# A change to a kernel

A Trainium2 kernel in raw Bass. Each change is traced through the code before it is run; then its result is given, and at the end why.

## The inputs

From the reference program:

~~~python
D_MODEL = 1024
BATCH = 1
SEQ = 256
DEPTH = 2
BRANCH_WIDTH = 512
N_BRANCHES = 3
HEAD_DIM = 64
NSA_HEADS = BRANCH_WIDTH // HEAD_DIM
NSA_KV_GROUPS = 2
NSA_GROUP = NSA_HEADS // NSA_KV_GROUPS
NSA_WIDTH = NSA_HEADS * HEAD_DIM
CMP_LEN = 32
CMP_STRIDE = 16
SLC_BLOCK = 64
SLC_TOPN = 16
WINDOW = 512
CMP_HIDDEN = 256
Q_BLOCK = 128
CONV_WIDTH = BRANCH_WIDTH
CONV_K = 3
RET_HEADS = 4
RET_HEAD_DIM = BRANCH_WIDTH // RET_HEADS
RET_WIDTH = RET_HEADS * RET_HEAD_DIM
RET_CHUNK = 128
ROPE_BASE = 10000.0
D_FF = 3584
N_EXPERTS = 8
TOP_K = 2
N_DENSE = (DEPTH + 1) // 2
N_MOE = DEPTH // 2
LN_EPS = 1e-5
ALPHA = (2.0 * DEPTH) ** 0.25
BETA = (8.0 * DEPTH) ** -0.25
SPLIT_SIZES = (NSA_WIDTH, 6 * NSA_KV_GROUPS * HEAD_DIM, 3 * NSA_HEADS,
               CONV_WIDTH, CONV_WIDTH, CONV_WIDTH,
               RET_WIDTH, RET_WIDTH, RET_WIDTH, RET_WIDTH,
               N_BRANCHES * D_MODEL)
IN_COLS = sum(SPLIT_SIZES)
_drawn_inputs = setup_inputs
def setup_inputs(seed: int = 0) -> dict:
    key = jax.random.key(seed)
    ks = jax.random.split(key, 24)
    f32 = jnp.float32
    def nrm(k, shape, scale):
        return jax.random.normal(k, shape, f32) * scale
    L = DEPTH
    return {
        "x": nrm(ks[0], (BATCH, SEQ, D_MODEL), 1.0),
        "w_in": nrm(ks[1], (L, D_MODEL, IN_COLS), D_MODEL ** -0.5),
        "cmp_pos": nrm(ks[2], (L, 2, CMP_LEN, HEAD_DIM), 0.1),
        "cmp_w1": nrm(ks[3], (L, 2, CMP_LEN * HEAD_DIM, CMP_HIDDEN), (CMP_LEN * HEAD_DIM) ** -0.5),
        "cmp_b1": nrm(ks[4], (L, 2, CMP_HIDDEN), 0.01),
        "cmp_w2": nrm(ks[5], (L, 2, CMP_HIDDEN, HEAD_DIM), CMP_HIDDEN ** -0.5),
        "cmp_b2": nrm(ks[6], (L, 2, HEAD_DIM), 0.01),
        "conv_w": nrm(ks[7], (L, CONV_K, CONV_WIDTH), CONV_K ** -0.5),
        "ret_gn_g": 1.0 + nrm(ks[8], (L, RET_WIDTH), 0.01),
        "ret_gn_b": nrm(ks[9], (L, RET_WIDTH), 0.01),
        "w_br": nrm(ks[10], (L, N_BRANCHES, BRANCH_WIDTH, D_MODEL), BETA * BRANCH_WIDTH ** -0.5),
        "w_out": nrm(ks[11], (L, D_MODEL, D_MODEL), BETA * D_MODEL ** -0.5),
        "ln1_g": 1.0 + nrm(ks[12], (L, D_MODEL), 0.01),
        "ln1_b": nrm(ks[13], (L, D_MODEL), 0.01),
        "ln2_g": 1.0 + nrm(ks[14], (L, D_MODEL), 0.01),
        "ln2_b": nrm(ks[15], (L, D_MODEL), 0.01),
        "ffn_gate": nrm(ks[16], (N_DENSE, D_MODEL, D_FF), D_MODEL ** -0.5),
        "ffn_up": nrm(ks[17], (N_DENSE, D_MODEL, D_FF), D_MODEL ** -0.5),
        "ffn_down": nrm(ks[18], (N_DENSE, D_FF, D_MODEL), BETA * D_FF ** -0.5),
        "moe_router": nrm(ks[19], (N_MOE, D_MODEL, N_EXPERTS), D_MODEL ** -0.5),
        "moe_gate": nrm(ks[20], (N_MOE, N_EXPERTS, D_MODEL, D_FF), D_MODEL ** -0.5),
        "moe_up": nrm(ks[21], (N_MOE, N_EXPERTS, D_MODEL, D_FF), D_MODEL ** -0.5),
        "moe_down": nrm(ks[22], (N_MOE, N_EXPERTS, D_FF, D_MODEL), BETA * D_FF ** -0.5),
    }
def setup_inputs(seed=0):
    import zlib
    import numpy as np
    out = dict(_drawn_inputs(seed))
    spreads = {}
    factors = {'cmp_pos': 8.0,
     'cmp_b1': 41.564,
     'cmp_b2': 37.054,
     'ret_gn_g': 34.754,
     'ret_gn_b': 33.178,
     'ln1_g': 2.925,
     'ln2_g': 3.163,
     'ln2_b': 2.989,
     'ln1_b': 4.248}
    for name, (base, spread) in spreads.items():
        noise = np.random.default_rng([zlib.crc32(name.encode()), seed]).standard_normal(out[name].shape)
        drawn = base * np.exp(spread * noise) if base else spread * noise
        out[name] = __import__('jax').numpy.asarray(drawn.astype(out[name].dtype))
    for name, factor in factors.items():
        out[name] = (out[name] * factor).astype(out[name].dtype)
    return out
~~~

## The kernel

This version passes the check below. Parts that the changes do not touch are left out, as marked.

~~~python
from contextlib import ExitStack
import numpy as np
import concourse.bass as bass
from concourse import mybir
F32 = mybir.dt.float32
F32R = mybir.dt.float32r
BF16 = mybir.dt.bfloat16
I32 = mybir.dt.int32
U32 = mybir.dt.uint32
ALU = mybir.AluOpType
ACT = mybir.ActivationFunctionType
AX_X = mybir.AxisListType.X
P = 128
D = 1024
T = 256
TT = T // P
L = 2
DK = D // P
WB = 512
DH = 64
NH = WB // DH
NG = 2
NR = NH // NG
CL, CS = 32, 16
NC = T // CS - 1
CH = 256
# ... lines 27 to 30 left out
NE = 8
NX = (2 * T) // (P + 1)
NI = NE + NX
EPS = 1e-5
ALPHA = (2.0 * L) ** 0.25
# ... lines 36 to 38 left out
MIX = 46
FFN = 6 * NB
LAYER = MIX + FFN
MOE0 = LAYER + MIX
# ... lines 43 to 47 left out
SB = 2
TB = 4
YB = 6
MB = 7
ZS, ZN = 82, NG * NC + 1
NORM_BANKS = (0, 1, 6, 7)
SCATTER = (YB, MB, TB, TB + 1)
# ... lines 55 to 65 left out
COMPRESS = (2, 4, 6, 8)
STEP0 = 10
RET0 = STEP0 + 2 * NS + 1
GROUP_ENDS = [j for j, s in enumerate(STEPS) if s[0] == "full" and s[3] == 1]
BRANCH0 = 24
OUT0 = 42
FIRST_BRANCH, MID_BRANCH, LAST_BRANCH = 0, 1, 2
# ... lines 73 to 80 stand in the diff
S_POS, S_B1, S_W2K, S_W2V, S_B2K, S_CONV, S_GNG, S_GNB, S_B2V = 0, 256, 260, 516, 644, 645, 657, 661, 665
S_W = S_B2V + DH
def unit_count(u, who):
# ... lines 84 to 86 left out
class Chain:
    def __init__(self, eng, sem):
        self.eng, self.sem, self.n = eng, sem, 0
    def mark(self, ins):
        ins.then_inc(self.sem, 1)
        self.n = self.n + 1
    def wait(self):
        self.eng.wait_ge(self.sem, self.n)
    def link(self, ins):
        self.mark(ins)
        self.wait()
def trunk(nc, wstream, x, consts, constb, small, ln, router, out):
    with ExitStack() as ctx:
        def sb(name, shape, dt=F32):
            return ctx.enter_context(nc.sbuf_tensor(name, shape, dt))
        def sem(name):
            return ctx.enter_context(nc.semaphore(name))
# ... lines 104 to 106 left out
        xT_hi = sb("xT_hi", [P, DK, T], F32R)
        xT_lo = sb("xT_lo", [P, DK, T], F32R)
        act_hi = sb("act_hi", [P, DK, T], F32R)
        act_lo = sb("act_lo", [P, DK, T], F32R)
        wr2 = sb("wr2", [P, DK, 2 * NE], F32R)
        X = sb("X", [P, TT, D])
# ... lines 113 to 124 left out
        rg = sb("rg", [P, 4, T])
# ... lines 126 to 135 left out
        cst = sb("cst", [P, C_W])
# ... lines 137 to 143 left out
        route = sb("route", [P, 640])
        slots = sb("slots", [P, TT, NI + 1])
        wts = sb("wts", [P, TT, NI + 1])
        table = sb("table", [1, 16], I32)
# ... lines 148 to 153 left out
        PS = ctx.enter_context(nc.psum_tensor("PS", [P, 8, 512], F32))
# ... lines 155 to 159 left out
        iota8 = cst[:, C_IOTA8:C_IOTA8 + NE]
        tri8 = cst[:, C_TRI8:C_TRI8 + NE * NE].rearrange("p (a b) -> p a b", a=NE)
# ... lines 162 to 165 left out
        before = cb[:, B_LT:B_LT + P]
# ... lines 167 to 178 left out
        y_hi = act_hi[:, :, :].rearrange("p a t -> p (a t)")[:, 512:512 + D]
        y_lo = act_lo[:, :, :].rearrange("p a t -> p (a t)")[:, 512:512 + D]
# ... lines 181 to 183 left out
        backT = act_hi[:, :, :].rearrange("p a t -> p (a t)")[:, 512 + D:512 + D + T]
        acc = merged[:, :, :].rearrange("p a t -> p (a t)").rearrange("p (t d) -> p t d", t=TT)
        xe_hi = xT_hi[:, :, 0:P]
        xe_lo = xT_lo[:, :, 0:P]
        hT_hi = act_hi[:, :, :].rearrange("p a t -> p (a t)")[:, 0:512]
        hT_lo = act_lo[:, :, :].rearrange("p a t -> p (a t)")[:, 0:512]
# ... lines 190 to 197 stand in the diff
        sub_used = sem("sub_used")
        half_unit = sem("half_unit")
        act_free, dve_free = sem("act_free"), sem("dve_free")
        const_in, lnp_in, wr_in, out_dma = (sem(n) for n in ("const_in", "lnp_in", "wr_in", "out_dma"))
        const_rdy = sem("const_rdy")
        id_in, pos_in = sem("id_in"), sem("pos_in")
        x_in = [sem(f"x_in{t}") for t in range(TT)]
        part_in = [sem(f"part_in{c}") for c in range(3)]
        norm_rdy, norm_ps, xT_hi_rdy, xT_rdy = (sem(n) for n in ("norm_rdy", "norm_ps", "xT_hi_rdy", "xT_rdy"))
        z_hi_rdy, vt_ps, v_rdy = sem("z_hi_rdy"), sem("vt_ps"), sem("v_rdy")
        hid_rdy, ht_ps, hbias_rdy, hidT_rdy, w2_ps, kc_rdy = (
            sem(n) for n in ("hid_rdy", "ht_ps", "hbias_rdy", "hidT_rdy", "w2_ps", "kc_rdy"))
        s_ps, max_rdy, exp_rdy, prob_rdy, pt_ps, ptA_rdy, ptD_rdy, av_ps, yA_hi, yA_lo = (
            sem(n) for n in ("s_ps", "max_rdy", "exp_rdy", "prob_rdy", "pt_ps", "ptA_rdy", "ptD_rdy", "av_ps",
                             "yA_hi", "yA_lo"))
        yB_hi, yB_lo = sem("yB_hi"), sem("yB_lo")
        rs_ps, inn_rdy, ra_ps, gvar_rdy, gstd_rdy, on_rdy, rt_ps, tanh_rdy, yC_rdy, yC_hi, yC_lo = (
            sem(n) for n in ("rs_ps", "inn_rdy", "ra_ps", "gvar_rdy", "gstd_rdy", "on_rdy",
                             "rt_ps", "tanh_rdy", "yC_rdy", "yC_hi", "yC_lo"))
        rot_rdy = sem("rot_rdy")
        m_rdy, m_hi, m_lo = sem("m_rdy"), sem("m_hi"), sem("m_lo")
# ... lines 219 to 226 stand in the diff
        rows_ps, rows_rdy, rows_out, rows_in = (sem(n) for n in ("rows_ps", "rows_rdy", "rows_out", "rows_in"))
        esilu_rdy, ehid_rdy, et_ps, ehT_hi, ehT_rdy, y_hi_rdy, y_rdy, scat_ps, acc_rdy = (
            sem(n) for n in ("esilu_rdy", "ehid_rdy", "et_ps", "ehT_hi", "ehT_rdy", "y_hi_rdy", "y_rdy", "scat_ps", "acc_rdy"))
        act_chain, dve_chain = sem("act_chain"), sem("dve_chain")
        block = ctx.enter_context(nc.Block())
        @block.sync
        def _(sp):
            sp.dma_start(ident, consts[:, C_ID:C_ID + P]).then_inc(id_in, 16)
            for t in range(TT):
                sp.dma_start(X[:, t, :], x[t * P:(t + 1) * P, :]).then_inc(x_in[t], 16)
            for c in range(4):
                at = slice(c * SUB // 4, (c + 1) * SUB // 4)
                sp.dma_start(raw[:, 0, at], wstream[0][:, at]).then_inc(landed[0] if c == 3 else part_in[c], 16)
            for t in range(1, RAW):
                sp.dma_start(raw[:, t], wstream[t]).then_inc(landed[t], 16)
                if t == 2:
                    sp.dma_start(sm[:, 0, 0:S_B1], small[0][:, 0:S_B1]).then_inc(pos_in, 16)
                if t == 3:
                    sp.dma_start(cst[:, P:C_W], consts[:, P:C_W]).then_inc(const_in, 16)
                    sp.dma_start(cstf, constb).then_inc(const_in, 16)
                    sp.dma_start(sm[:, 0, S_B1:S_W], small[0][:, S_B1:S_W]).then_inc(const_in, 16)
                    sp.dma_start(sm[:, 1, :], small[1]).then_inc(const_in, 16)
            rest = NSUBS - RAW
            def load(slot, src, index):
                sp.wait_ge(lo_done, index - RAW + 1)
                sp.dma_start(raw[:, slot], src).then_inc(landed[slot], 16)
            with sp.Fori(0, rest // RAW) as i:
                for c in range(RAW):
                    t = i * RAW + (RAW + c)
# ... lines 256 to 262 stand in the diff
                    e = sp.value_load(table[0:1, bass.ds(i, 1)], min_val=0, max_val=NE - 1)
                    with sp.Fori(0, FFN // RAW) as b:
                        for c in range(RAW):
                            t = e * FFN + b * RAW + (MOE0 + c)
# ... lines 267 to 271 left out
        def _(pe):
# ... lines 273 to 289 left out
            def first_unit(n, bank, slot, ready=None):
                pe.wait_ge(xT_hi_rdy, 2 * TT * (n + 1))
                pe.wait_ge(xT_rdy, 2 * TT * n + 1)
                o = fm_first(bank, slot, 0, ready)
                pe.wait_ge(xT_rdy, 2 * TT * (n + 1))
# ... lines 295 to 352 left out
            def stay_busy(n):
                for _ in range(n):
                    mm(PS[:, SB, :], identb, cb[:, 0:512], start=True, stop=True)
            def to_features(n):
                for t in range(TT):
                    if n == 0:
                        if t == 0:
                            pe.wait_ge(id_in, 16)
                        else:
# ... lines 362 to 368 stand in the diff
                        last = nc.tensor.transpose(PS[:, NORM_BANKS[2 * t + k // 4], (k % 4) * P:(k % 4 + 1) * P],
                                                   X[:, t, k * P:(k + 1) * P], ident)
                        if k % 4 == 3:
                            last.then_inc(norm_ps, 1)
                stay_busy(3 if n else 8)
            def mixer(l):
# ... lines 375 to 396 left out
                def compress(s):
                    kv, half = divmod(COMPRESS.index(s), 2)
# ... lines 399 to 527 left out
                def branch(s, b):
                    half = (s - BRANCH0 - 6 * b) // 5
# ... lines 530 to 533 left out
                    slots = slice(4 if b == MID_BRANCH else 0, 8 if b == MID_BRANCH else 4)
# ... lines 535 to 596 left out
            def dense():
# ... lines 598 to 630 left out
                    up(b, s, "up")
                    up(b + 1, s + 2, "gate")
                    down(b, s + 4)
# ... lines 634 to 655 stand in the diff
                mm(PS[:, 0, NE:2 * NE], before, m[1], start=True, stop=False)
# ... lines 657 to 666 stand in the diff
                    if k % 4 == 3:
                        last.then_inc(gather_ps, 1)
            def row_numbers(i):
                pe.wait_ge(pick_rdy, i + 1)
                for t in range(TT):
                    last = mm(PS[:, SB, 0:2], pick_b[:, t, :], token[:, t, :], start=(t == 0), stop=(t == TT - 1))
                last.then_inc(rows_ps, 1)
            def gathered(i):
                pe.wait_ge(rows_in, i * 16)
                for k in range(DK):
                    last = nc.tensor.transpose(PS[:, TB + k // 4, (k % 4) * P:(k % 4 + 1) * P],
                                               xg[:, k * P:(k + 1) * P], ident)
# ... lines 679 to 687 stand in the diff
                    return hT_hi[:, k * P:(k + 1) * P], hT_lo[:, k * P:(k + 1) * P]
                def lhs_last(k, t):
                    return hL_hi[:, k, :], hL_lo[:, k, :]
                def up_half(s, at, bank, n):
                    sub_ready(s)
                    tm_block([(bank, 0, 0)], at % RING, lhs_x, range(4 * n, 4 * n + 4), 512, n == 0,
                             n == 1).then_inc(sub_used, 1)
# ... lines 695 to 707 left out
                def slots_to_tokens(i):
                    pe.wait_ge(back_rdy, i + 1)
                    pe.wait_ge(acc_rdy, i * 4 + 3)
# ... lines 711 to 726 left out
                def scatter(i):
                    pe.wait_ge(bt_rdy, i + 1)
                    for n in range(4):
                        c, t = divmod(n, 2)
                        if t == 0:
                            pe.wait_ge(y_rdy, i * 2 + (c + 1))
                        o, to, of = PS[:, SCATTER[n], :], backT[:, t * P:(t + 1) * P], slice(c * 512, (c + 1) * 512)
                        mm(o, to, y_hi[:, of], start=True, stop=False)
# ... lines 735 to 742 stand in the diff
                    up_half(s0 + 3, MOE0 + 3, 1, 1)
                    body(i * NB, s0 + 4, MOE0 + 4, i)
                    with pe.Fori(1, NB - 2) as b:
                        body(i * NB + b, s0 + b * 6 + 4, MOE0 + 4)
                    body(i * NB + (NB - 2), s0 + (FFN - 8), MOE0 + 4, last=True)
                    gathered(i + 1)
                    down(i * NB + (NB - 1), s0 + (FFN - 2), MOE0 + 4, False, True, lhs_last)
                pe.wait_ge(xe_rdy, n_items * 2 + 2)
# ... lines 751 to 763 left out
        def _(act):
            activate = nc.scalar.activation
            chain = Chain(act, act_chain)
            def split(at, k=0):
                act.wait_ge(landed[at % RAW], (k + (at // RAW + 1)) * 16)
                if at >= RING:
                    act.wait_ge(sub_used, k * 6 + (at - RING + 1))
                src = raw[:, at % RAW]
                activate(w_hi[:, at % RING, 0:SUB // 2], src[:, 0:SUB // 2], ACT.Copy).then_inc(half_done, 1)
                activate(w_hi[:, at % RING, SUB // 2:SUB], src[:, SUB // 2:SUB], ACT.Copy).then_inc(hi_done, 1)
            def split_first():
                for c in range(4):
                    at = slice(c * SUB // 4, (c + 1) * SUB // 4)
                    act.wait_ge(landed[0] if c == 3 else part_in[c], 16)
                    activate(w_hi[:, 0, at], raw[:, 0, at], ACT.Copy).then_inc(
                        (part_hi, part_hi, half_done, hi_done)[c], 1)
            def norm(n):
                if n == 3:
                    act.wait_ge(wr_in, 16)
                    activate(wr2[:, :, 0:NE], wr, ACT.Copy).then_inc(wr_hi_rdy, 1)
                for t in range(TT if n else 0):
                    act.wait_ge(var_rdy, TT * (n - 1) + t + 1)
# ... lines 786 to 798 stand in the diff
                base = LAYER * l
                def pa(u):
                    return PS[:, PA[u % 2], :].rearrange("p (c t) -> p c t", c=2)
                def after(s):
# ... lines 803 to 817 left out
                    if s in (1, 3):
                        c = s - 1
                        activate(qT[:, c:c + 2], pa(HEAD[s]), ACT.Copy).then_inc(act_free, 1)
                    elif s == 0:
                        for g in range(NG):
                            for par in range(2):
                                activate(z[par * DH:(par + 1) * DH, 0, :, g].rearrange("p v r q -> p v q r"),
                                         pa(0)[g * DH:(g + 1) * DH, :, par::2].rearrange("p v (q r) -> p v q r", r=8),
                                         ACT.Copy).then_inc(z_hi_rdy, 1)
# ... lines 827 to 832 left out
                    elif s == 9:
                        activate(ngT[:, :], pa(5)[0:3 * NH, 0, :], ACT.Tanh, scale=0.5).then_inc(act_free, 1)
                    elif s == 8:
                        activate(hid[0:ZS, :], PS[0:ZS, YB, :], ACT.Copy).then_inc(hid_rdy, 1)
                    elif s in (10, 11):
                        c = 2 * (s - 10)
                        activate(bufA[:, c:c + 2], pa(s), ACT.Copy).then_inc(act_free, 1)
                    elif s == 15:
                        act.wait_ge(dve_free, unit_count(NU - 1, "dve") * l + unit_count(U_CONV_B + 1, "dve"))
                        activate(act_hi[:, 0:4], bufC[:, :, :], ACT.Copy).then_inc(yB_hi, 1)
                    elif s in (20, 21):
                        c = (s - 20) * T
                        activate(rv[:, :, c:c + T], pa(s), ACT.Copy).then_inc(act_free, 1)
                    elif s in (22, 23):
                        c = 2 * (s - 22)
                        activate(rg[:, c:c + 2], pa(s), ACT.Copy).then_inc(act_free, 1)
                    else:
# ... lines 850 to 859 left out
                        activate(G[:, c:c + 2], pa(u), ACT.Tanh, scale=0.5).then_inc(act_free, 1)
                def merged_hi(half):
                    for n in range(2):
                        act.wait_ge(m_rdy, 4 * l + 2 * half + n + 1)
                        c = 4 * half + 2 * n
                        s = (c + 4) % DK
                        activate(act_hi[:, s:s + 2], merged[:, c:c + 2], ACT.Copy, scale=0.5).then_inc(m_hi, 1)
                def exps(j):
                    kind, qt, g, a = STEPS[j]
                    act.wait_ge(max_rdy, NS * l + j + 1)
                    if kind == "cmp":
                        activate(cprob[:, :, :], cprob[:, :, :], ACT.Exp, scale=DH ** -0.5).then_inc(exp_rdy, 1)
# ... lines 872 to 897 left out
                for s in range(MIX):
# ... lines 899 to 914 left out
                    if s == STEP0 - 1:
                        act.wait_ge(vt_ps, l + 1)
                        activate(gate[:, :, :].rearrange("p t c -> p (t c)"), PS[:, TB, 0:TT * 24], ACT.Copy,
                                 bias=0.5, scale=0.5).then_inc(v_rdy, 1)
                    if s == RET0:
                        load_norm(2 * l + 1)
                    if s == RET0 + 1:
                        act.wait_ge(rs_ps, RH * (l + 1))
                        activate(rkT, rg[:, :, :], ACT.Tanh, scale=0.5).then_inc(tanh_rdy, 1)
                        act.wait_ge(gvar_rdy, l + 1)
                        activate(rstd[:, 0:8], mv[:, 0:8, 1], ACT.Sqrt, bias=eps[:, :]).then_inc(gstd_rdy, 1)
                    if s == RET0 + 3:
                        act.wait_ge(yC_rdy, l + 1)
                        activate(act_hi[:, 0:4], bufC[:, :, :], ACT.Copy).then_inc(yC_hi, 1)
            def dense():
# ... lines 930 to 936 left out
                def hidden_half(b, n):
                    act.wait_ge(hid_ff, b * 2 + (n + 1))
                    activate(act_hi[:, 2 * n:2 * n + 2], hidden[:, 2 * n:2 * n + 2], ACT.Copy).then_inc(hT_hi_rdy, 1)
# ... lines 940 to 955 left out
            def experts():
                def gather(i):
                    for c in range(2):
                        act.wait_ge(gather_ps, i * 2 + (c + 1))
                        activate(xe_hi[:, 4 * c:4 * c + 4, :], PS[:, TB + c, :].rearrange("p (k t) -> p k t", k=4),
                                 ACT.Copy).then_inc(xe_hi_rdy, 1)
# ... lines 962 to 964 left out
                def hidden_block(n):
                    act.wait_ge(et_ps, n + 1)
                    activate(hT_hi, PS[:, YB, :], ACT.Copy).then_inc(ehT_hi, 1)
                def hidden_last(n):
                    act.wait_ge(et_ps, n + 1)
                    activate(hL_hi, PS[:, YB, :].rearrange("p (k t) -> p k t", k=4), ACT.Copy).then_inc(ehT_hi, 1)
                def body(n, k, s, item=None, last=False):
                    for c in range(6):
                        if c == 5 and last:
                            hidden_last(n + 1)
                        if c == 2:
                            act.wait_ge(ehid_rdy, n + 1)
                            silu_block(n + 1, s + 1)
                            if item is not None:
                                act.wait_ge(bt_ps, item + 1)
# ... lines 980 to 986 stand in the diff
                activate(backT, cst[:, 0:T], ACT.Copy, scale=0.0).then_inc(bt_rdy, 1)
                with act.Fori(0, n_items) as i:
                    s0 = i * FFN + MOE0
                    split(MOE0 + 2, i * NB)
                    split(MOE0 + 3, i * NB)
                    silu_block(i * NB, s0 + 1)
                    split(MOE0 + 4, i * NB)
# ... lines 994 to 1003 left out
                    act.wait_ge(sub_used, s0 + FFN)
                    for c in range(2):
                        activate(y_hi[:, c * 512:(c + 1) * 512], PS[:, SB + c, :], ACT.Copy).then_inc(y_hi_rdy, 1)
# ... lines 1007 to 1017 left out
            norm(2)
            mixer(1)
            norm(3)
# ... lines 1021 to 1028 stand in the diff
            norm(4)
            for t in range(TT):
                act.wait_ge(norm_rdy, 2 * TT * 3 + 2 * t + 2)
                act.dma_start(out[t * P:(t + 1) * P, :], X[:, t, :]).then_inc(out_dma, 16)
# ... lines 1033 to 1038 stand in the diff
                if i:
                    pool.wait_ge(rows_in, 16 * i)
                nc.gpsimd.indirect_dma_start(xg, None, x_rows, bass.IndirectOffsetOnAxis(ap=rows[:, 0:1], axis=0),
                                             bounds_check=T - 1, oob_is_err=False).then_inc(rows_in, 16)
            pool.wait_ge(rows_in, 16 * NI)
        @block.vector
        def _(dve):
            v = nc.vector
            chain = Chain(dve, dve_chain)
            def split(at, k=0):
                src = raw[:, at % RAW]
                dve.wait_ge(half_done, k * 6 + (at + 1))
                v.tensor_tensor(w_lo[:, at % RING, 0:SUB // 2], src[:, 0:SUB // 2], w_hi[:, at % RING, 0:SUB // 2],
                                ALU.subtract)
                dve.wait_ge(hi_done, k * 6 + (at + 1))
                v.tensor_tensor(w_lo[:, at % RING, SUB // 2:SUB], src[:, SUB // 2:SUB],
                                w_hi[:, at % RING, SUB // 2:SUB], ALU.subtract).then_inc(lo_done, 1)
# ... lines 1056 to 1071 left out
            def norm_tokens(n, t):
# ... lines 1073 to 1101 left out
                for c in cs:
                    v.scalar_tensor_tensor(X[:, t, c], X[:, t, c], rstd[:, t:t + 1], lnp[:, 1, c], ALU.mult,
                                           ALU.add).then_inc(norm_rdy, 1)
            def norm(n):
                if n == 3:
                    dve.wait_ge(wr_hi_rdy, 1)
                    v.tensor_tensor(wr2[:, :, NE:2 * NE], wr, wr2[:, :, 0:NE], ALU.subtract).then_inc(wr_rdy, 1)
                for t in range(TT if n else 0):
                    norm_tokens(n, t)
                if n < 4:
                    for b in range(4):
                        t, c = divmod(b, 2)
                        dve.wait_ge(xT_hi_rdy, 4 * n + b + 1)
                        at = (slice(None), slice(4 * c, 4 * c + 4), slice(t * P, (t + 1) * P))
                        v.tensor_tensor(xT_lo[at], PS[:, NORM_BANKS[b], :].rearrange("p (k t) -> p k t", k=4),
                                        xT_hi[at], ALU.subtract).then_inc(xT_rdy, 1)
# ... lines 1118 to 1124 stand in the diff
                def pa(u):
                    return PS[:, PA[u % 2], :].rearrange("p (c t) -> p c t", c=2)
                def conv(k):
                    for c in range(4):
                        w = sm[:, l, S_CONV + 4 * k + c:S_CONV + 4 * k + c + 1]
                        if k == 2:
                            last = v.tensor_scalar(bufC[:, c, :], bufB[:, c, 2:T + 2], w, None, ALU.mult)
# ... lines 1132 to 1135 left out
                def rotary(dst, u):
# ... lines 1137 to 1140 left out
                    v.tensor_tensor(tmp[64:128], pa(u)[0:64], sin[0:64], ALU.mult).then_inc(dve_free, 1)
                    dve.wait_ge(dve_free, unit_count(NU - 1, "dve") * l + unit_count(u, "dve"))
                    v.tensor_tensor(dst, dst, tmp[:, :, :], ALU.add).then_inc(rot_rdy, 1)
                def gated(u, b, c):
                    g = G[:, c % 4:c % 4 + 2]
                    if b == FIRST_BRANCH:
                        v.scalar_tensor_tensor(merged[:, c:c + 2], g, 1.0, pa(u), ALU.add,
                                               ALU.mult).then_inc(dve_free, 1)
                        return
                    v.scalar_tensor_tensor(tmp[:, :, :], g, 1.0, pa(u), ALU.add, ALU.mult).then_inc(dve_free, 1)
                    dve.wait_ge(dve_free, unit_count(NU - 1, "dve") * l + unit_count(u, "dve"))
                    o = merged[:, c:c + 2]
                    if b == LAST_BRANCH:
                        v.tensor_tensor(o, o, tmp[:, :, :], ALU.add).then_inc(m_rdy, 1)
# ... lines 1155 to 1157 left out
                def after(s, ms=(0, 1)):
# ... lines 1159 to 1189 left out
                    elif s in (12, 13):
                        c = 2 * (s - 12)
                        dve.wait_ge(act_free, unit_count(NU - 1, "act") * l + unit_count(U_CONV_C + s - 12, "act"))
                        v.tensor_tensor(bufB[:, c:c + 2, 2:T + 2], pa(s - 4), bufA[:, c:c + 2],
                                        ALU.mult).then_inc(dve_free, 1)
# ... lines 1195 to 1210 left out
                    elif BRANCH0 <= s < OUT0:
# ... lines 1212 to 1214 left out
                        half = n // 5
# ... lines 1216 to 1312 left out
                def retained():
# ... lines 1314 to 1319 left out
                    v.scalar_tensor_tensor(bufC[:, :, :], bufC[:, :, :], 0.5, rkT, ALU.mult,
                                           ALU.mult).then_inc(yC_rdy, 1)
# ... lines 1322 to 1369 left out
            def dense():
                f0 = MIX
                def hidden_half(b, s, n):
                    dve.wait_ge(sub_used, s + 1)
                    dve.wait_ge(silu_rdy, b * 2 + (n + 1))
                    v.tensor_tensor(hidden[:, 2 * n:2 * n + 2], PS[:, 6 + n, :].rearrange("p (c t) -> p c t", c=2),
                                    silu[:, 2 * n:2 * n + 2], ALU.mult).then_inc(hid_ff, 1)
# ... lines 1377 to 1389 left out
                for c in range(2):
                    hidden_half(NB - 1, f0 + FFN - 4 + c, c)
                    split(f0 + FFN - 4 + c + RING)
            def routing():
                def at(a, n, k):
# ... lines 1395 to 1405 stand in the diff
                for t in range(TT):
                    last = v.max_index(idx8[:, t, :], mx[:, t, :], lg[:, t, :])
                link(last)
                link(v.tensor_copy(ix, idx8[:, :, :]))
                io = iota8.unsqueeze(1).broadcast_to([P, TT, NE])
                def wide(a):
                    return a.broadcast_to([P, TT, NE])
# ... lines 1413 to 1420 stand in the diff
                link(v.reciprocal(p1, s))
                link(v.tensor_tensor(p2, e, p1, ALU.mult))
# ... lines 1423 to 1469 stand in the diff
                last.then_inc(pick_rdy, 1)
            def picks(i):
                for t in range(TT):
                    last = v.tensor_scalar(pick_b[:, t, :], iota, slots[:, t, bass.ds(i, 1)], None, ALU.is_equal)
                last.then_inc(pick_rdy, 1)
            def row_numbers(i):
                dve.wait_ge(rows_ps, i)
                v.tensor_copy(rows[:, :], PS[:, SB, 0:1]).then_inc(rows_rdy, 1)
            def gather(i):
                for c in range(2):
                    dve.wait_ge(xe_hi_rdy, i * 2 + (c + 1))
                    v.tensor_tensor(xe_lo[:, 4 * c:4 * c + 4, :], PS[:, TB + c, :].rearrange("p (k t) -> p k t", k=4),
                                    xe_hi[:, 4 * c:4 * c + 4, :], ALU.subtract).then_inc(xe_rdy, 1)
            def experts():
                n_items = dve.value_load(table[0:1, NX + 1:NX + 2], min_val=NE, max_val=NI)
                def hidden_block(n, s):
                    dve.wait_ge(sub_used, s + 1)
                    dve.wait_ge(esilu_rdy, n + 1)
                    v.tensor_tensor(hidden_e, PS[:, 1, :], silu_e, ALU.mult).then_inc(ehid_rdy, 1)
# ... lines 1489 to 1508 left out
                def add_scattered(i, ns):
                    for n in ns:
# ... lines 1511 to 1513 left out
                        if n == 0:
                            dve.wait_ge(acc_rdy, i * 4 + 1)
                        v.scalar_tensor_tensor(o, PS[:, SCATTER[n], :], wts[:, t, bass.ds(i, 1)], o, ALU.mult,
                                               ALU.add).then_inc(acc_rdy, 1)
                def lower_y(i):
                    for c in range(2):
# ... lines 1520 to 1527 stand in the diff
                        last = v.tensor_scalar(back[:, t, :], iota, slots[:, t, bass.ds(i, 1)], None, ALU.is_equal)
                    last.then_inc(back_rdy, 1)
                    dve.wait_ge(gather_ps, i * 2 + 2)
                    picks(i + 1)
                    split(MOE0 + 2, i * NB)
                    split(MOE0 + 3, i * NB)
# ... lines 1534 to 1537 left out
                    body(i * NB, i * NB, s0 + 4, i)
                    with dve.Fori(1, NB - 2) as b:
                        body(i * NB + b, i * NB + b, s0 + b * 6 + 4)
                    k = i * NB + (NB - 2)
                    body(k, k, s0 + (FFN - 8), last=True)
                    k = i * NB + (NB - 1)
# ... lines 1544 to 1549 stand in the diff
                dve.wait_ge(acc_rdy, n_items * 4 + 5)
            v.memset(cb[:, 0:512], 0.0).then_inc(warm_rdy, 1)
            v.memset(bufB[:, :, 0:2], 0.0)
# ... lines 1553 to 1568 left out
def host_layout(a):
# ... lines 1570 to 1576 left out
    for l in range(L):
# ... lines 1578 to 1587 left out
        for kv_ in range(2):
            w1 = a["cmp_w1"][l, kv_].reshape(16, P, CH)
# ... lines 1590 to 1615 left out
    def wide(w):
# ... lines 1617 to 1628 left out
    for l in range(L):
# ... lines 1630 to 1633 left out
        w2 = a["cmp_w2"][l].reshape(2, 2, P, DH)
# ... lines 1635 to 1647 left out
def constants():
# ... lines 1649 to 1654 left out
        at = C_DEC + 256 * h
# ... lines 1656 to 1659 left out
    c[:, C_COS:C_COS + T] = np.tile(np.cos(ang), (2, 1))
    c[:, C_SIN:C_SIN + T] = np.concatenate([np.sin(ang), -np.sin(ang)])
    c[:, C_IOTA:C_IOTA + P] = i
    c[:, C_IOTA8:C_IOTA8 + NE] = np.arange(NE)
    c[:, C_TRI8:C_TRI8 + NE * NE] = np.tril(np.ones((NE, NE)), -1).reshape(-1)
    q = np.arange(T).reshape(TT, P).T
# ... lines 1666 to 1672 stand in the diff
    b = np.zeros((P, B_W), np.float32)
    b[:, B_ID:B_ID + P] = np.eye(P)
    b[:, B_MASK + P:B_MASK + 2 * P] = np.where(i[None, :] <= i[:, None], 0, NEG)
    b[:, B_CMP:B_CMP + TT * NC] = np.where(ok, 0, NEG).reshape(P, -1)
# ... lines 1677 to 1695 left out
~~~

## The check

Each version is built for the chip and then run in the instruction-level simulator with its race detector on. The run must end, and the outputs must be finite and agree with the reference within bounds. A version can fail by a data race, a semaphore race, a deadlock, NaN or inf, wrong values, a read of memory that it has not written, or a refusal by the build. The simulator fills memory that was never written with NaN and refuses most reads of bytes that still belong to an earlier tile.

## Change 1, to the kernel above

~~~diff
--- before.py
+++ after.py
@@ -73,8 +73,7 @@
 C_ID, C_DEC, C_COS, C_SIN, C_IOTA, C_IOTA8, C_TRI8, C_VALID = 0, 128, 1152, 1408, 1664, 1792, 1800, 1864
 C_ONES = C_VALID + TT * NC
 C_FOLD = C_ONES + NC
-C_FOLD8 = C_FOLD + ZN
-C_W = C_FOLD8 + NE
+C_W = C_FOLD + ZN
 B_ID, B_MASK, B_CMP, B_LT, B_ONE = 0, 128, 384, 384 + TT * NC, 512 + TT * NC
 B_TOK = B_ONE + 128
 B_W = B_TOK + 2 * TT
@@ -190,8 +189,7 @@
         hL_hi = xT_hi[:, 0:4, P:2 * P]
         hL_lo = xT_lo[:, 0:4, P:2 * P]
         wr = bufA[:, 0, 0:DK * NE].rearrange("p (k c) -> p k c", k=DK)
-        logT = rg[0:2 * NE, 0, :]
-        fold8 = cst[0:2 * NE, C_FOLD8:C_FOLD8 + NE]
+        logits = PS[:, SB + 1:TB + 2:2, 0:2 * NE]
         landed = [sem(f"landed{i}") for i in range(RAW)]
         half_done, hi_done, lo_done = sem("half_done"), sem("hi_done"), sem("lo_done")
         part_hi, part_rdy, warm_rdy = sem("part_hi"), sem("part_rdy"), sem("warm_rdy")
@@ -219,8 +217,8 @@
         tok_ps, half_ps = sem("tok_ps"), sem("half_ps")
         var_rdy, std_rdy = sem("var_rdy"), sem("std_rdy")
         silu_rdy, hid_ff, hT_hi_rdy, hT_rdy = (sem(n) for n in ("silu_rdy", "hid_ff", "hT_hi_rdy", "hT_rdy"))
-        wr_hi_rdy, wr_rdy, log_ps, logT_rdy, log2_ps, cnt_in, cnt_ps, table_rdy = (
-            sem(n) for n in ("wr_hi_rdy", "wr_rdy", "log_ps", "logT_rdy", "log2_ps", "cnt_in", "cnt_ps", "table_rdy"))
+        wr_hi_rdy, wr_rdy, log_ps, cnt_in, cnt_ps, table_rdy, wts_rdy, pool_chain = (
+            sem(n) for n in ("wr_hi_rdy", "wr_rdy", "log_ps", "cnt_in", "cnt_ps", "table_rdy", "wts_rdy", "pool_chain"))
         router_exp, router_exped = sem("router_exp"), sem("router_exped")
         pick_rdy, back_rdy, gather_ps, xe_hi_rdy, xe_rdy, bt_ps, bt_rdy = (
             sem(n) for n in ("pick_rdy", "back_rdy", "gather_ps", "xe_hi_rdy", "xe_rdy", "bt_ps", "bt_rdy"))
@@ -256,7 +254,7 @@
                     load(c, wstream[bass.ds(t, 1)].rearrange("a p c -> (a p) c"), t)
             for t in range(RAW + rest // RAW * RAW, NSUBS):
                 load(t % RAW, wstream[t], t)
-            sp.wait_ge(table_rdy, 1)
+            sp.wait_ge(table_rdy, 2)
             extra = sp.value_load(table[0:1, NX:NX + 1], min_val=0, max_val=NX)
             with sp.If(extra > 0):
                 with sp.Fori(0, extra) as i:
@@ -362,7 +360,9 @@
                             stay_busy(2)
                         pe.wait_ge(x_in[t], 16)
                     elif t == 1:
-                        stay_busy(16)
+                        if n == 3:
+                            router_high(0)
+                        stay_busy(9 if n == 3 else 16)
                     for k in range(DK):
                         if n and k % 4 == 0:
                             pe.wait_ge(norm_rdy, 2 * TT * (n - 1) + 2 * t + k // 4 + 1)
@@ -634,22 +634,22 @@
                 b = NB - 1
                 up(b, f0 + 2 + 6 * b, "up")
                 down(b, f0 + 4 + 6 * b, final=True)
+            def router_high(t):
+                if t == 0:
+                    pe.wait_ge(wr_rdy, 1)
+                pe.wait_ge(xT_hi_rdy, TT * 2 * 3 + 2 * t + 2)
+                for k in range(DK):
+                    mm(logits[:, t, :], xT_hi[:, k, t * P:(t + 1) * P], wr2[:, k, :], start=(k == 0), stop=False)
             def router_logits():
-                pe.wait_ge(wr_rdy, 1)
-                pe.wait_ge(xT_hi_rdy, TT * 2 * 4)
-                pe.wait_ge(xT_rdy, TT * 2 * 3 + 1)
-                for k in range(DK):
-                    mm(PS[0:2 * NE, 0, 0:T], wr2[:, k, :], xT_hi[:, k, :], start=(k == 0), stop=False)
-                pe.wait_ge(xT_rdy, TT * 2 * 4)
-                for k in range(DK):
-                    last = mm(PS[0:2 * NE, 0, 0:T], wr2[:, k, :], xT_lo[:, k, :], start=False, stop=(k == DK - 1))
+                router_high(1)
+                for t in range(TT):
+                    for k in range(DK):
+                        if k % 4 == 0:
+                            pe.wait_ge(xT_rdy, TT * 2 * 3 + 2 * t + k // 4 + 1)
+                        last = mm(logits[:, t, :], xT_lo[:, k, t * P:(t + 1) * P], wr2[:, k, :], start=False,
+                                  stop=(k == DK - 1))
                 last.then_inc(log_ps, 1)
-                stay_busy(2)
-                pe.wait_ge(logT_rdy, 1)
-                for t in range(TT):
-                    last = mm(PS[:, 1, t * NE:(t + 1) * NE], logT[:, t * P:(t + 1) * P], fold8, start=True, stop=True)
-                last.then_inc(log2_ps, 1)
-                stay_busy(9)
+                stay_busy(7)
                 pe.wait_ge(cnt_in, 1)
                 m = [chosen_b[:, t, :] for t in range(TT)]
                 mm(PS[:, 0, 0:NE], before, m[0], start=True, stop=True)
@@ -657,10 +657,11 @@
                 mm(PS[:, 0, NE:2 * NE], ones, m[0], start=False, stop=True)
                 mm(PS[:, 0, 2 * NE:3 * NE], ones, m[0], start=True, stop=False)
                 mm(PS[:, 0, 2 * NE:3 * NE], ones, m[1], start=False, stop=True).then_inc(cnt_ps, 1)
-                stay_busy(8)
-            def gather_first():
-                pe.wait_ge(pick_rdy, 1)
-                for k in range(DK):
+                stay_busy(4)
+            def gather_first(half):
+                if half == 0:
+                    pe.wait_ge(pick_rdy, 1)
+                for k in range(4 * half, 4 * half + 4):
                     for t in range(TT):
                         last = mm(PS[:, TB + k // 4, (k % 4) * P:(k % 4 + 1) * P], X[:, t, k * P:(k + 1) * P],
                                   pick[:, t, :], start=(t == 0), stop=(t == TT - 1))
@@ -679,9 +680,10 @@
                     if k % 4 == 3:
                         last.then_inc(gather_ps, 1)
             def experts():
-                gather_first()
+                gather_first(0)
                 pe.wait_ge(table_rdy, 1)
                 n_items = pe.value_load(table[0:1, NX + 1:NX + 2], min_val=NE, max_val=NI)
+                gather_first(1)
                 def lhs_x(k, t):
                     return xe_hi[:, k, :], xe_lo[:, k, :]
                 def lhs_h(k, t):
@@ -735,8 +737,9 @@
                         mm(o, to, y_lo[:, of], start=False, stop=True).then_inc(scat_ps, 1)
                 with pe.Fori(0, n_items) as i:
                     s0 = i * FFN + MOE0
+                    pe.wait_ge(xe_rdy, i * 2 + 1)
+                    up_half(s0, MOE0, 0, 0)
                     pe.wait_ge(xe_rdy, i * 2 + 2)
-                    up_half(s0, MOE0, 0, 0)
                     up_half(s0 + 1, MOE0 + 1, 0, 1)
                     scatter(i)
                     up_half(s0 + 2, MOE0 + 2, 1, 0)
@@ -786,13 +789,16 @@
                     activate(rstd[:, t:t + 1], mv[:, t, 1:2], ACT.Sqrt, bias=eps[:, :]).then_inc(std_rdy, 1)
                     if n < 3 or (n == 3 and t == 0):
                         split(NEXT[n] - 2 + t + RING)
-                if n < 4:
-                    for b in range(4):
-                        act.wait_ge(norm_ps, 4 * n + b + 1)
-                        t, c = divmod(b, 2)
-                        activate(xT_hi[:, 4 * c:4 * c + 4, t * P:(t + 1) * P],
-                                 PS[:, NORM_BANKS[b], :].rearrange("p (k t) -> p k t", k=4),
-                                 ACT.Copy).then_inc(xT_hi_rdy, 1)
+                    if n == 3:
+                        high(n, 2 * t)
+                        high(n, 2 * t + 1)
+                for b in range(4 if n < 3 else 0):
+                    high(n, b)
+            def high(n, b):
+                act.wait_ge(norm_ps, 4 * n + b + 1)
+                t, c = divmod(b, 2)
+                activate(xT_hi[:, 4 * c:4 * c + 4, t * P:(t + 1) * P],
+                         PS[:, NORM_BANKS[b], :].rearrange("p (k t) -> p k t", k=4), ACT.Copy).then_inc(xT_hi_rdy, 1)
             def load_norm(n):
                 act.dma_start(lnp[:, :, :], ln[n - 1].partition_broadcast(P)).then_inc(lnp_in, 16)
             def mixer(l):
@@ -980,7 +986,6 @@
                                 activate(backT, PS[:, MB, 0:T], ACT.Copy).then_inc(bt_rdy, 1)
                             hidden_block(n)
                         split(MOE0 + 6 + c, k)
-                activate(y_hi, cst[:, 0:D], ACT.Copy, scale=0.0).then_inc(y_hi_rdy, 2)
                 gather(0)
                 act.wait_ge(table_rdy, 1)
                 n_items = act.value_load(table[0:1, NX + 1:NX + 2], min_val=NE, max_val=NI)
@@ -1021,8 +1026,9 @@
             act.wait_ge(norm_rdy, 2 * TT * 3)
             act.dma_start(x_rows.rearrange("(t p) d -> p t d", p=P), X[:, :, :]).then_inc(rows_out, 16)
             load_norm(4)
-            act.wait_ge(log_ps, 1)
-            activate(logT, PS[0:2 * NE, 0, 0:T], ACT.Copy).then_inc(logT_rdy, 1)
+            activate(acc, X[:, :, :], ACT.Copy, scale=ALPHA).then_inc(acc_rdy, 1)
+            activate(y_hi, cst[:, 0:D], ACT.Copy, scale=0.0).then_inc(y_hi_rdy, 2)
+            activate(y_lo, cst[:, 0:D], ACT.Copy, scale=0.0).then_inc(y_rdy, 2)
             act.wait_ge(router_exp, 1)
             activate(route[:, 96:98], route[:, 98:100], ACT.Exp).then_inc(router_exped, 1)
             experts()
@@ -1033,6 +1039,41 @@
             act.wait_ge(out_dma, 16 * TT)
         @block.gpsimd
         def _(pool):
+            g = nc.gpsimd
+            link = Chain(pool, pool_chain).link
+            def at(a, n, k):
+                return route[:, a:a + n * k].rearrange("p (n k) -> p n k", n=n)
+            pos, wgt = slots[:, :, 0:NE], wts[:, :, 1:NE + 1]
+            over, pr = route[:, 160:168], at(192, NE, NE)
+            past, sel = at(144, TT, NE), at(256, NX, NE)
+            every = at(320, (1 + 2 * TT) * NX, NE)
+            named = every[:, 0:NX]
+            chosen = [[every[:, (1 + 2 * t + n) * NX:(2 + 2 * t + n) * NX] for t in range(TT)] for n in range(2)]
+            def sums(a):
+                for w in (4, 2, 1):
+                    link(g.tensor_tensor(a[:, :, 0:w], a[:, :, 0:w], a[:, :, w:2 * w], ALU.add))
+                return a[:, :, 0]
+            wide = over.unsqueeze(1).broadcast_to([P, NX, NE])
+            pool.wait_ge(table_rdy, 1)
+            link(g.tensor_tensor(pr, tri8, over.unsqueeze(1).broadcast_to([P, NE, NE]), ALU.mult))
+            rank = sums(pr)
+            g.tensor_scalar(past, pos, float(1 - P), None, ALU.add)
+            for j in range(NX):
+                last = g.tensor_scalar(sel[:, j, :], rank, float(j), None, ALU.is_equal)
+            link(last)
+            link(g.tensor_tensor(sel, sel, wide, ALU.mult))
+            g.tensor_tensor(named, sel, iota8.unsqueeze(1).broadcast_to([P, NX, NE]), ALU.mult)
+            pool.wait_ge(wts_rdy, 1)
+            for t in range(TT):
+                for n, of in enumerate((past, wgt)):
+                    last = g.tensor_tensor(chosen[n][t], sel, of[:, t, :].unsqueeze(1).broadcast_to([P, NX, NE]),
+                                           ALU.mult)
+            link(last)
+            total = sums(every)
+            for t in range(TT):
+                g.tensor_scalar(slots[:, t, NE:NI], total[:, (1 + 2 * t) * NX:(2 + 2 * t) * NX], -1.0, None, ALU.add)
+                g.tensor_copy(wts[:, t, NE + 1:NI + 1], total[:, (2 + 2 * t) * NX:(3 + 2 * t) * NX])
+            g.tensor_copy(table[0:1, 0:NX], total[0:1, 0:NX]).then_inc(table_rdy, 1)
             pool.wait_ge(rows_out, 16)
             for i in range(NI):
                 pool.wait_ge(rows_rdy, i + 1)
@@ -1118,7 +1159,7 @@
                         if n == 0 and b >= 2:
                             first_part(b - 2)
                     if n:
-                        for t in range(2 if n < 3 else 1):
+                        for t in range(2 if n < 3 else 0):
                             split(NEXT[n] - 2 + t + RING)
             def mixer(l):
                 base = LAYER * l
@@ -1395,11 +1436,10 @@
                     return route[:, a:a + n * k].rearrange("p (n k) -> p n k", n=n)
                 lg, mx, ix, m1, m2, ch = (at(16 * n, TT, NE) for n in range(6))
                 link = chain.link
-                v.tensor_scalar(acc, X[:, :, :], ALPHA, None, ALU.mult).then_inc(acc_rdy, 1)
                 v.memset(wts[:, :, 0], 0.0)
                 link(v.memset(slots[:, :, NI], -1.0))
-                dve.wait_ge(log2_ps, 1)
-                link(v.tensor_copy(lg, PS[:, 1, 0:TT * NE].rearrange("p (n k) -> p n k", n=TT)))
+                dve.wait_ge(log_ps, 1)
+                link(v.reduce_sum(lg, logits.rearrange("p t (h e) -> p t e h", h=2), AX_X))
                 for t in range(TT):
                     last = v.max(mx[:, t, :], lg[:, t, :])
                 link(last)
@@ -1413,8 +1453,22 @@
                 v.tensor_tensor(m1, io, wide(ix[:, :, 0:1]), ALU.is_equal)
                 link(v.tensor_tensor(m2, io, wide(ix[:, :, 1:2]), ALU.is_equal))
                 v.tensor_tensor(chosen_b[:, :, :], m1, m2, ALU.add).then_inc(cnt_in, 1)
-                v.tensor_tensor(ch, m1, m2, ALU.add)
+                link(v.tensor_tensor(ch, m1, m2, ALU.add))
+                pos, wgt = slots[:, :, 0:NE], wts[:, :, 1:NE + 1]
+                over, count, po = route[:, 160:168], route[:, 184:185], at(144, TT, NE)
+                dve.wait_ge(cnt_ps, 1)
+                link(v.scalar_tensor_tensor(po, PS[:, 0, 0:TT * NE].rearrange("p (n k) -> p n k", n=TT), 1.0, ch,
+                                            ALU.add, ALU.mult))
+                link(v.tensor_scalar(pos, po, -1.0, None, ALU.add))
+                picks_first()
                 v.tensor_tensor(route[:, 98:100], mx[:, :, 1], mx[:, :, 0], ALU.subtract).then_inc(router_exp, 1)
+                link(v.tensor_scalar(over, PS[:, 0, 2 * NE:3 * NE], float(P), None, ALU.is_gt))
+                link(v.reduce_sum(count, over, AX_X))
+                v.tensor_copy(table[0:1, NX:NX + 1], count[0:1, :])
+                v.tensor_scalar(table[0:1, NX + 1:NX + 2], count[0:1, :], float(NE), None,
+                                ALU.add).then_inc(table_rdy, 1)
+                split(MOE0 + 1)
+                gather(0)
                 dve.wait_ge(router_exped, 1)
                 e, s, p1, p2 = (route[:, a:a + 2] for a in (96, 100, 102, 104))
                 link(v.tensor_scalar(s, e, 1.0, None, ALU.add))
@@ -1423,47 +1477,8 @@
                 w1, w2 = at(112, TT, NE), at(128, TT, NE)
                 v.tensor_tensor(w1, m1, wide(p1.unsqueeze(2)), ALU.mult)
                 link(v.tensor_tensor(w2, m2, wide(p2.unsqueeze(2)), ALU.mult))
-                pos, wgt = slots[:, :, 0:NE], wts[:, :, 1:NE + 1]
-                v.tensor_tensor(wgt, w1, w2, ALU.add)
-                dve.wait_ge(cnt_ps, 1)
-                po = at(144, TT, NE)
-                link(v.scalar_tensor_tensor(po, PS[:, 0, 0:TT * NE].rearrange("p (n k) -> p n k", n=TT), 1.0, ch,
-                                            ALU.add, ALU.mult))
-                link(v.tensor_scalar(pos, po, -1.0, None, ALU.add))
-                picks_first()
-                over, rank, pr = route[:, 160:168], route[:, 168:176], at(192, NE, NE)
-                sel, named = at(256, NX, NE), at(256 + NX * NE, NX, NE)
-                link(v.tensor_scalar(over, PS[:, 0, 2 * NE:3 * NE], float(P), None, ALU.is_gt))
-                link(v.tensor_tensor(pr, tri8, over.unsqueeze(1).broadcast_to([P, NE, NE]), ALU.mult))
-                v.reduce_sum(rank, pr, AX_X)
-                count = route[:, 184:185]
-                link(v.reduce_sum(count, over, AX_X))
-                past = at(144, TT, NE)
-                v.tensor_scalar(past, pos, float(1 - P), None, ALU.add)
-                link(v.tensor_tensor(sel, rank.unsqueeze(1).broadcast_to([P, NX, NE]),
-                                     iota8[:, 0:NX].unsqueeze(2).broadcast_to([P, NX, NE]), ALU.is_equal))
-                link(v.tensor_tensor(sel, sel, over.unsqueeze(1).broadcast_to([P, NX, NE]), ALU.mult))
-                chosen = [at(320 + TT * NX * NE * n, TT * NX, NE).rearrange("p (t j) e -> p t j e", t=TT)
-                          for n in range(2)]
-                v.tensor_tensor(named, sel, iota8.unsqueeze(1).broadcast_to([P, NX, NE]), ALU.mult)
-                for t in range(TT):
-                    for n, of in enumerate((past, wgt)):
-                        last = v.tensor_tensor(chosen[n][:, t], sel, of[:, t, :].unsqueeze(1).broadcast_to([P, NX, NE]),
-                                               ALU.mult)
-                link(last)
-                number = route[:, 186:186 + NX]
-                v.reduce_sum(number, named, AX_X)
-                for t in range(TT):
-                    v.reduce_sum(slots[:, t, NE:NI], chosen[0][:, t], AX_X)
-                    last = v.reduce_sum(wts[:, t, NE + 1:NI + 1], chosen[1][:, t], AX_X)
-                link(last)
-                v.tensor_scalar(slots[:, :, NE:NI], slots[:, :, NE:NI], -1.0, None, ALU.add)
-                v.tensor_copy(table[0:1, 0:NX], number[0:1, :])
-                v.tensor_copy(table[0:1, NX:NX + 1], count[0:1, :])
-                v.tensor_scalar(table[0:1, NX + 1:NX + 2], count[0:1, :], float(NE), None,
-                                ALU.add).then_inc(table_rdy, 1)
+                v.tensor_tensor(wgt, w1, w2, ALU.add).then_inc(wts_rdy, 1)
                 dve.wait_ge(table_rdy, 1)
-                gather(0)
             def picks_first():
                 for t in range(TT):
                     last = v.tensor_scalar(pick[:, t, :], iota, slots[:, t, 0:1], None, ALU.is_equal)
@@ -1520,8 +1535,6 @@
                         dve.wait_ge(y_hi_rdy, i * 2 + (c + 1))
                         of = slice(c * 512, (c + 1) * 512)
                         v.tensor_tensor(y_lo[:, of], PS[:, SB + c, :], y_hi[:, of], ALU.subtract).then_inc(y_rdy, 1)
-                dve.wait_ge(y_hi_rdy, 2)
-                v.tensor_copy(y_lo, y_hi).then_inc(y_rdy, 2)
                 with dve.Fori(0, n_items) as i:
                     s0 = i * FFN + MOE0
                     for t in range(TT):
@@ -1544,6 +1557,7 @@
                     split(MOE0 + 6, k)
                     gather(i + 1)
                     split(MOE0 + 7, k)
+                    dve.wait_ge(table_rdy, 2)
                     lower_y(i + 1)
                 v.memset(stat[:, 0:1], 0.0).then_inc(rows_rdy, NX)
                 add_scattered(n_items, range(4))
@@ -1666,7 +1680,6 @@
     ok = q[:, :, None] >= (np.arange(NC) * CS + CL - 1)[None, None, :]
     c[:, C_VALID:C_VALID + TT * NC] = ok.reshape(P, -1)
     c[:, C_ONES:C_ONES + NC] = 1
-    c[:2 * NE, C_FOLD8:C_FOLD8 + NE] = np.tile(np.eye(NE), (2, 1))
     for h in range(2):
         for j in range(ZN):
             c[48 * h + 16 * (j // NC) + j % NC, C_FOLD + j] = 1
~~~

### Trace

1. The diff in order.
 - `C_FOLD8` goes; `C_W = C_FOLD + ZN`.
 - `logT`, `fold8` become `logits = PS[:, SB + 1:TB + 2:2, 0:2 * NE]`.
 - Semaphores: `logT_rdy`, `log2_ps` out; `wts_rdy`, `pool_chain` in.
 - SP waits `table_rdy` 2.
 - PE: `router_high(0)` inside `to_features(3)`; logits computed token-major; `gather_first` in halves; loop waits `xe_rdy` in two steps.
 - ACT: `high` per token for n=3; ACT now writes `acc`, `y_hi`, `y_lo`.
 - Pool: overflow table, `slots` 8..10, `wts` 9..11, `table[0:3]`.
 - DVE: split of `MOE0 + 1` and `gather(0)` move, routing is reordered, `table_rdy` 2 is awaited in the loop.
 - Host: fold8 constant dropped.

2. Constants. NX = 512 // 129 = 3, NI = 11. C_ONES = 1864 + 30 = 1894, C_FOLD = 1909, C_W = 1909 + 31 = 1940. `cst[:, 0:D]` takes 1024 columns, inside 1940, all loaded by `id_in` and `const_in`. No printed use of C_FOLD8 remains.

3. `logits`: the slice 3:6:2 is banks 3 and 5, columns 0..15. Token 0 goes to bank 3, token 1 to bank 5; each has its own `start=(k == 0)`, so neither group clears the other's bits. `stay_busy` writes bank 2. Could token 0's matmul hit a bank DVE still reads for token 1's norm? `norm_tokens` is mostly left out. The old code ran `stay_busy(16)` into bank 2 at that same point, which fits token 0 in banks 2 and 3 and token 1 in 4 and 5; the deciding lines are not printed, and no printed line contradicts it. Bank 5 is written only by `router_high(1)`, after `xT_hi_rdy` 16, which follows token 1's norm.

4. Handshake for n=3. ACT t=0: `var_rdy`, Sqrt, split, then `high(3, 0)` and `high(3, 1)` wait `norm_ps` 13 and 14. PE's token 0 transposes need `norm_rdy` 9 and 10, which DVE gives after std t=0. PE then waits `wr_rdy` 1 and `xT_hi_rdy` 12 + 2 = 14. Is there a cycle through token 1? ACT reaches t=1 after the two highs; those need only token 0 transposes. DVE's `norm_tokens(3, 1)` waits on ACT's second Sqrt and PE's token 1 transposes wait on DVE. No cycle. DVE's later loop waits `xT_hi_rdy` 13..16 in order, raising `xT_rdy` to 16. PE low matmuls wait 13, 14, 15, 16, matching b = 2t + c.

5. Values. Each logit has hi and lo input against hi and lo weights, in columns 0..7 and 8..15. `reduce_sum` over `p t e h` adds column e to e+8, giving [P, 2, 8]. `log_ps` sits on the last matmul; matmuls complete in program order (the Trainium skill, TensorE page), so both banks are done. The following `stay_busy(7)` is in bank 2, no collision with DVE in 3 and 5. DVE may read two banks in one instruction, and has one PSUM input.

6. ACT's moved writes. `norm_rdy` 12 is all of X for norm 3. Is `merged` (alias of `acc`) or `act_hi`/`act_lo` still being read? Their readers are the mixer's output projection and its preparation; the norm consumed the results, so norm_rdy comes after them. `acc_rdy` gets 1 from ACT; DVE waits `i * 4 + 1` before its first add, so its increments follow. `y_rdy`: ACT adds 2; DVE's next increment is in `lower_y(1)`, behind `y_hi_rdy` 3, which ACT raises later in its own order. PE's `scatter(0)` waits 1 and 2, satisfied by ACT alone. No wait is met by competing increments. Lines 181-183 are left out, so a hidden alias of `y_lo` cannot be checked.

7. The DVE/ACT/PE cycle in routing. DVE raises `pick_rdy` in `picks_first`, then `router_exp`, then `table_rdy` 1, then split `MOE0 + 1` (ACT's half ran in norm(3)), then `gather(0)` needing `xe_hi_rdy`. ACT needs `router_exp` (already raised), then `gather_ps`. PE does half 0 on `pick_rdy`, waits `table_rdy` 1 (raised before DVE's gather), then half 1. Every wait has an earlier producer. `router_exped` is raised by ACT before its gather; DVE waits for it after. Closed.

8. Pool indices. pr 192:256, sel 256:280, every 320:440, all within route's 640. `past` at 144:160 reuses `po`; DVE's last use of `po` was linked before `table_rdy` 1, for which Pool waits. chosen: rows 3:6, 6:9, 9:12, 12:15; totals are read back as 3:6 and 9:12 for slots, 6:9 and 12:15 for weights. They agree. rank[e] is the sum over e' of tri times over; `sel[:, j, :]` equals (rank == j), then times over, as before. The three-step sum over 8 is linked at every step. `past` and `named` are unlinked themselves, but later marks on the in-order queue come before their readers, each on the same partitions and so the same Q7 core; the Trainium skill's GPSIMD hazard concerns partitions of another core. No PSUM operand appears: `over` is an SBUF copy made by DVE.

9. Readers of Pool output. SP waits 2 before `table[3]` and `table[i]`. PE, ACT and DVE load `table[4]`, written by DVE before 1; Pool writes 0..2. Pool waits 1 before it raises 2, so increments are ordered. DVE at i=0 reads slots 0 and 1 and wts 0, all DVE-written; it then waits `table_rdy` 2, so `picks(8)` at i=7 and later are covered. `wts_rdy` follows `wgt`. Pool needs nothing from the loop before raising 2, so there is no deadlock there.

10. Earlier bank 0 write in the expert loop. `xe_rdy` 2i + 1 follows ACT and DVE half 0, k 0..3, exactly what `up_half(s0, …, 0, 0)` reads. For i=0 DVE's read of counts in bank 0 (`over`) precedes its gather. For later i, ACT's silu read of bank 0 precedes its `gather(i + 1)` in order. Bank 1 and scatter's banks 4 and 5 still come after 2i + 2.

11. Split count: DVE drops one in norm(3) and does `MOE0 + 1` in routing, so `lo_done` keeps its sequence before `MOE0 + 2`.

12. Forecast: a pass. The riskiest new access is PE's write of bank 3 during token 1's norm; `xT_hi_rdy` 14 orders it after token 0's reads, with the bank layout resting on left-out lines.

Verdict before the run: it passes the check (chance of passing: 79 in 100).

### Result

The version passed the check. It also gave the right result on a Trainium2 chip.

## Why change 1 passed

A near version failed with a data race:

~~~text
RaceCondition: Single-core race (core 0)
READ(route) without proper synchronization with prior op WRITE(route) which is DVE instruction #740, but this READ is only synchronized with DVE instructions through #739.
Prior Instruction I-9239 : DVE TensorTensor out=[dt.float32@route_set+80:[[640, 128], [1, 16]]] in=[dt.float32@route_set+48:[[640, 128], [1, 16]], dt.float32@route_set+64:[[640, 128], [1, 16]]] op=AluOpType.add 
[cut]
~~~

From that version to this one:

~~~diff
--- before.py
+++ after.py
@@ -1454,5 +1454,5 @@
                 link(v.tensor_tensor(m2, io, wide(ix[:, :, 1:2]), ALU.is_equal))
                 v.tensor_tensor(chosen_b[:, :, :], m1, m2, ALU.add).then_inc(cnt_in, 1)
-                v.tensor_tensor(ch, m1, m2, ALU.add)
+                link(v.tensor_tensor(ch, m1, m2, ALU.add))
                 pos, wgt = slots[:, :, 0:NE], wts[:, :, 1:NE + 1]
                 over, count, po = route[:, 160:168], route[:, 184:185], at(144, TT, NE)
~~~

The change removes distance between a write and its read on VectorE. In the earlier kernel `v.tensor_tensor(ch, m1, m2, ALU.add)` had no link, but several linked instructions (the first is `link(v.tensor_scalar(s, e, 1.0, None, ALU.add))`) stood between it and the read of `ch` that forms `po`. Each link marks a later instruction of the same in-order engine and waits on it.

In the near version `po` is formed almost at once, after only `dve.wait_ge(cnt_ps, 1)`. That wait traces back through PE to `cnt_in`, raised by the write of `chosen_b`, the instruction just before `ch`. It therefore says nothing about `ch`. The added `link(...)` around `ch` is what orders the read.

The near run shows the gap. Its unsynchronized write is #740, an add into `route_set+80` from +48 and +64, which are `ch` (16·5), `m1` (16·3) and `m2` (16·4). The read is ordered only through #739, which fits the `chosen_b` add. The message does not print the reader; it is likely the `po` instruction.

The rule comes from the message and agrees with the Trainium skill's VectorE page: the pipeline DRAIN does not make a same-engine read-after-write safe without a semaphore. The near version on a chip: not run. This version gave the right result there.

The trace in hindsight. The forecast was right, but the trace never examined the link on `ch`. Step 7 covered the reordered routing only for deadlock, and step 12 named bank 3 as the riskiest access, so the line that the near run shows to be decisive went unmentioned.

One sentence of step 3 is too strong: bank 5 is not written only by `router_high(1)`, since the low matmuls of `router_logits` and later `gather_first(1)` write it too, but PE issues these after `router_high(1)`, so the ordering that the step draws stands. The numbers recount: C_W 1940, `every` 320:440, `norm_ps` 13 and 14, `xT_hi_rdy` 14, `table[3]` and `table[4]`.

Step 3 rested on left-out norm lines, step 6 on left-out lines for an alias, and steps 7 and 11 on the unprinted `NEXT`. The pass shows that none of these broke this run under the race detector.

To carry over. When a change moves a read closer to its producer on VectorE, check which instruction the remaining waits actually cover: a round trip through another engine started by the preceding instruction does not cover the producer, which then needs a link on itself or on a later compute instruction of the same engine before the read, a round trip started by one of these, or an explicit drain.
